# A change to a kernel

A Trainium2 kernel in raw Bass. Each change is traced through the code before it is run; then its result is given, and at the end why.

## The inputs

From the reference program:

~~~python
D_MODEL = 1024
BATCH = 1
SEQ = 1024
DEPTH = 2
DEC_BATCH = 1
DEC_SEQ = 32
PAST_LEN = 256
CHUNK = 64
QBLOCK = 128
HEAD_DIM = 64
N_RET = 6
N_FOX = 6
N_DIFF = 6
DIFF_QK = HEAD_DIM // 2
RET_W = N_RET * HEAD_DIM
FOX_W = N_FOX * HEAD_DIM
DIFF_W = N_DIFF * HEAD_DIM
MIX_W = RET_W + FOX_W + DIFF_W
IN_W = 4 * RET_W + 3 * FOX_W + N_FOX + 3 * DIFF_W
D_FF = 4 * D_MODEL
ROPE_THETA = 10000.0
EPS = 1e-6
FORGET_BIAS = 3.0
kernel_name = 'hybrid_streaming_encoder_step'
_drawn_inputs = setup_inputs
def setup_inputs(seed: int = 0) -> dict:
    key = jax.random.key(seed)
    ks = jax.random.split(key, 32)
    f32 = jnp.float32
    def nrm(k, shape, scale):
        return jax.random.normal(k, shape, f32) * scale
    return {
        'x_prompt': nrm(ks[0], (BATCH, SEQ, D_MODEL), 1.0),
        'x_sample': nrm(ks[1], (DEC_BATCH, DEC_SEQ, D_MODEL), 1.0),
        'cache_fox_k': nrm(ks[2], (DEPTH, DEC_BATCH, PAST_LEN, N_FOX, HEAD_DIM), 1.0),
        'cache_fox_v': nrm(ks[3], (DEPTH, DEC_BATCH, PAST_LEN, N_FOX, HEAD_DIM), 1.0),
        'cache_fox_logf': jax.nn.log_sigmoid(nrm(ks[4], (DEPTH, DEC_BATCH, PAST_LEN, N_FOX), 1.0) + FORGET_BIAS),
        'cache_diff_k': nrm(ks[5], (DEPTH, DEC_BATCH, PAST_LEN, N_DIFF, HEAD_DIM), 1.0),
        'cache_diff_v': nrm(ks[6], (DEPTH, DEC_BATCH, PAST_LEN, N_DIFF, HEAD_DIM), 1.0),
        'state_ret': nrm(ks[7], (DEPTH, DEC_BATCH, N_RET, HEAD_DIM, HEAD_DIM), 0.5),
        'c_prompt': nrm(ks[8], (BATCH, D_MODEL), 1.0),
        'c_sample': nrm(ks[9], (DEC_BATCH, D_MODEL), 1.0),
        'norm1_g': 1.0 + nrm(ks[10], (DEPTH, D_MODEL), 0.05),
        'norm2_g': 1.0 + nrm(ks[11], (DEPTH, D_MODEL), 0.05),
        'w_ada': nrm(ks[12], (DEPTH, D_MODEL, 6 * D_MODEL), D_MODEL ** -0.5),
        'b_ada': nrm(ks[13], (DEPTH, 6 * D_MODEL), 0.02),
        'w_in': nrm(ks[14], (DEPTH, D_MODEL, IN_W), D_MODEL ** -0.5),
        'b_forget': FORGET_BIAS + nrm(ks[15], (DEPTH, N_FOX), 0.1),
        'ret_norm_g': 1.0 + nrm(ks[16], (DEPTH, RET_W), 0.05),
        'ret_norm_b': nrm(ks[17], (DEPTH, RET_W), 0.02),
        'lam_q1': nrm(ks[18], (DEPTH, DIFF_QK), 0.1),
        'lam_k1': nrm(ks[19], (DEPTH, DIFF_QK), 0.1),
        'lam_q2': nrm(ks[20], (DEPTH, DIFF_QK), 0.1),
        'lam_k2': nrm(ks[21], (DEPTH, DIFF_QK), 0.1),
        'diff_norm_g': 1.0 + nrm(ks[22], (DEPTH, DIFF_W), 0.05),
        'w_out': nrm(ks[23], (DEPTH, MIX_W, D_MODEL), MIX_W ** -0.5),
        'w_up': nrm(ks[24], (DEPTH, D_MODEL, D_FF), D_MODEL ** -0.5),
        'w_down': nrm(ks[25], (DEPTH, D_FF, D_MODEL), D_FF ** -0.5),
        'final_g': 1.0 + nrm(ks[26], (D_MODEL,), 0.05),
    }
def setup_inputs(seed=0):
    import zlib
    import numpy as np
    out = dict(_drawn_inputs(seed))
    spreads = {}
    factors = {'cache_fox_logf': 12.008,
     'ret_norm_g': 3.54,
     'ret_norm_b': 8.0,
     'lam_q1': 3.147,
     'lam_q2': 2.898,
     'lam_k2': 5.83,
     'diff_norm_g': 2.706}
    for name, (base, spread) in spreads.items():
        noise = np.random.default_rng([zlib.crc32(name.encode()), seed]).standard_normal(out[name].shape)
        drawn = base * np.exp(spread * noise) if base else spread * noise
        out[name] = __import__('jax').numpy.asarray(drawn.astype(out[name].dtype))
    for name, factor in factors.items():
        out[name] = (out[name] * factor).astype(out[name].dtype)
    return out
~~~

## The kernel

This version passes the check below. Parts that the changes do not touch are left out, as marked.

~~~python
import numpy as np
import concourse.bass as bass
import concourse.mybir as mybir
D, FF, L = 1024, 4096, 2
TP, TS, PAST, CHUNK = 1024, 32, 256, 64
T = TP + TS
KB = D // 128
HD, PAIRS = 64, 3
GW = 352
GROUPS = T // GW
QT = 9
NKEY = T + PAST
# ... lines 13 to 19 left out
OUT1_BASE = 38
# ... lines 21 to 47 left out
PRODUCTS = key_products()
NP = len(PRODUCTS)
# ... lines 50 to 54 left out
DIFFS, FOXES = 12, 6
COMPS = DIFFS + FOXES
SLOTS = COMPS * NP
def component(u):
    return (2, u // 4, u % 4) if u < DIFFS else (1, (u - DIFFS) // 2, (u - DIFFS) % 2)
# ... lines 60 to 62 left out
def first_of(p):
    return 4 * p if p < 3 else DIFFS + 2 * (p - 3)
def last_of(p):
    return 4 * p + 3 if p < 3 else DIFFS + 2 * (p - 3) + 1
# ... lines 67 to 75 left out
ROW_LEAD, TURN_LAG = 8, 2
def ring_table():
    at = []
    for u in range(COMPS):
        for r in range(NR):
            at.append((NP * (u - 1) + r - ROW_LEAD, 0, "row", u, r))
        at.append((NP * (u - 1) + NR - 1 - ROW_LEAD + TURN_LAG, 1, "turn", u, 0))
    for j in range(3):
        for g in range(GROUPS):
            at.append((NP * (4 * j + 4) + 12, 2, "mean", j, g))
    for i in range(24):
        at.append((NP * DIFFS + 23 + i, 3, "out", i, 0))
    return sorted(at)
RING = ring_table()
NRING = len(RING)
FIRST_SLOT = RING[0][0]
# ... lines 92 to 97 stand in the diff
def loads_after(u):
    return {0: [6], 1: [7], 2: [8], 3: [9], 4: [10], 5: [11], 7: [12], 9: [13], 11: [14], 12: [15], 13: [16],
            14: [17]}.get(u, [])
STACK_DMAS = {2: 7, 1: 9}
def stacked(u):
    return sum(16 * STACK_DMAS[component(v)[0]] for v in range(u % 6, u + 1, 6))
STACKED = [stacked(12 + z) for z in range(6)]
P_ITEMS = 54
SLOT_OF = ([2, 0, 1, 1] * PAIRS + [0, 1, 0, 1] + [0, 1, 2, 3, 0, 1, 2, 0, 3] * 2 + [1, 2, 0, 1] + [2, 0, 1, 2])
class Chain:
    def __init__(self, eng, sem):
        self.eng, self.sem, self.k = eng, sem, 0
    def mark(self, ins):
        ins.then_inc(self.sem, 1)
        self.k += 1
        return self.k
    def link(self, ins):
        self.eng.wait_ge(self.sem, self.mark(ins))
# ... lines 116 to 123 left out
def build(nc, I, O):
# ... lines 125 to 169 left out
    vec = sb("vec", [128, L, 3, 3])
# ... lines 171 to 185 left out
    mix_hi, e = at("mix_hi", [128, PAIRS * T], F32R, region_a)
    mix_lo, region_b = at("mix_lo", [128, PAIRS * T], F32R, e)
# ... lines 188 to 240 left out
    za = [None, None]
    za[0], e = at("za0", [128, T], F32, e)
    za[1], e = at("za1", [128, T], F32, e)
    zb, e = at("zb", [128, T], F32, e)
    z_sq, e = at("z_sq", [128, T], F32, e)
# ... lines 246 to 254 left out
    def S(name):
        return nc.alloc_semaphore(name)
    passed, const_in, x_in, layer_in, act_self, dve_self, pool_hi = S("passed"), S("const_in"), S("x_in"), S("layer_in"), S("act_self"), S("dve_self"), S("pool_hi")
    pool_self = S("pool_self")
    act_done, dve_done = S("act_done"), S("dve_done")
    ada_in = [S(f"ada_in{i}") for i in range(ADA_SLOTS)]
    raw_in = [S("raw_in0"), S("raw_in1")]
    raw_used, w_ready, w_used = S("raw_used"), S("w_ready"), S("w_used")
    cond_exp, cond_ready = S("cond_exp"), S("cond_ready")
    ada_done, ada_part, mod_ps, mod_kept = S("ada_done"), S("ada_part"), S("mod_ps"), S("mod_kept")
    lam_dot, lam_exp = S("lam_dot"), S("lam_exp")
    sq_ready, sq_ready_dve, sq_used, rb_ready, tn_ready, hi_ready, lo_ready = [
        S(n) for n in ("sq_ready", "sq_ready_dve", "sq_used", "rb_ready", "tn_ready", "hi_ready", "lo_ready")]
    up_ps, up_relu, up_hi, up_lo, down_ps, down_kept, sq_kept = [
        S(n) for n in ("up_ps", "up_relu", "up_hi", "up_lo", "down_ps", "down_kept", "sq_kept")]
    out_ps, out_kept = S("out_ps"), S("out_kept")
    y_ready, y_out = S("y_ready"), S("y_out")
    f_ps, f_kept, f_sums, f_split, f_ln, f_z, f_log, f_turned, f_tok, f_cum, f_rows, f_wsplit, f_in, f_cache, f_out = [
        S(n) for n in ("f_ps", "f_kept", "f_sums", "f_split", "f_ln", "f_z", "f_log", "f_turned", "f_tok", "f_cum", "f_rows", "f_wsplit", "f_in",
                       "f_cache", "f_out")]
    M = [{n: S(f"ret_{n}") for n in (
        "proj", "qk_kept", "v_kept", "turned", "qkT_kept", "o_ps", "o_kept", "stat", "rstd", "normed", "mix_turned",
        "mix_hi_kept", "mix_lo_kept", "u_ps", "state_kept", "s_ps", "s_kept", "gate_ps", "gate_exp", "gate_kept", "y_pre",
        "y_gated", "decay_in", "state_in", "state_out")}]
    rows_in, rope_in, p_ps, p_kept, rot_in, rot_c, qk32, qk_hi, qk_lo, ck_in = [
        S(n) for n in ("rows_in", "rope_in", "p_ps", "p_kept", "rot_in", "rot_c", "qk32", "qk_hi", "qk_lo", "ck_in")]
    q_out, k_out = [S(f"q_out{p}") for p in range(6)], [S(f"k_out{p}") for p in range(6)]
    v_out = [S("v_out0"), S("v_out1")]
    stk_in = [S(f"stk_in{z}") for z in range(6)]
# ... lines 284 to 290 stand in the diff
    LAYER = [[(ada_bias[:, li], "b_ada"), (norm_g[:, li], "norm_g"), (vec[:, li], "vec"), (bias_f[:, li:li + 1], "b_forget"),
              (lam_v[:, li], "lam"), (lam_c[:, li], "c_lam")] for li in range(L)]
    def settle(e):
        e.sem_inc(passed, 1)
    def from_layer(name, li):
        src = I[name][ds(li, 1)]
        dims = "abcdef"[:len(src.shape) - 1]
        return src.rearrange(f"o {' '.join(dims)} -> (o {dims[0]}) {' '.join(dims[1:])}")
    def pair_ap(a, n):
        src = a[ds(n, 1)]
        dims = "abcdef"[:len(src.shape) - 1]
        return src.rearrange(f"o {' '.join(dims)} -> (o {dims[0]}) {' '.join(dims[1:])}")
    def begin(e, li, p):
        e.wait_ge(act_done, li * PHASES + (p + PRIME))
        e.wait_ge(dve_done, li * PHASES + (p + PRIME))
    PASSES = [(w_hi, 0), (w_lo, 0), (w_hi, 1)]
    def unit_passes(slot):
# ... lines 308 to 310 left out
    with nc.Block() as block:
        @block.sync
        def _(sp):
# ... lines 314 to 325 left out
            def stack_load(li, u):
# ... lines 327 to 340 left out
                else:
                    f, r = 2 * ((u - DIFFS) % 3), slice(64 * a, 64 * a + 64)
# ... lines 343 to 361 left out
            def row_load(li, u):
                m = component(u)[0]
                q = qb_[u % 6] if m == 2 else qb_[2 * ((u - DIFFS) % 3) + 1]
                r0 = 96 if m == 2 else 66
                sp.wait_ge(r_used, li * NRING + RING_INDEX["turn", u, 0] + 1)
# ... lines 367 to 369 left out
            def attend(li):
# ... lines 371 to 384 left out
                for u in range(COMPS):
                    if u + 1 < COMPS:
                        row_load(li, u + 1)
                    for w in loads_after(u):
                        sp.wait_ge(st, li * SLOTS + (u + 1) * NP)
# ... lines 390 to 392 left out
                        if w == DIFFS:
                            sp.wait_ge(f_rows, (li + 1) * 32)
                        stack_load(li, w)
                    for p in range(2, 6):
                        if u == last_of(p - 2) + 1:
                            sp.wait_ge(pv, li * SLOTS + u * NP)
# ... lines 399 to 403 left out
            for li in range(L):
                for u in range(OUT1_BASE + 1):
# ... lines 406 to 417 left out
        def _(pool):
            pool.sem_inc(raw_used, PRIME - 1)
            def split(li, u, uc, slot, width, used):
                pool.wait_ge(raw_in[uc % 2], (li * (NU // 2) + (u - uc % 2) // 2 + 1 if isinstance(u, int) else u) * 16)
                pool.wait_ge(w_used, used)
                settle(pool)
                hi, lo = (w3_hi[:], w3_lo[:]) if slot == 3 else (w_hi[:, slot, 0:width], w_lo[:, slot, 0:width])
                pool.tensor_copy(hi, raw[:, uc % 2, 0:width]).then_inc(pool_hi, 1)
                pool.wait_ge(pool_hi, 1)
                pool.sem_clear(pool_hi)
                pool.tensor_tensor(lo, raw[:, uc % 2, 0:width], hi.bitcast(F32), ALU.subtract).then_inc(w_ready, 1)
                pool.wait_ge(w_ready, li * NU + u + 1 if isinstance(u, int) else used_after[0])
                pool.sem_inc(raw_used, 1)
            def values_framed(li):
                pool.wait_ge(p_ps, (li + 1) * P_ITEMS)
                pool.memset(vb[0][:, :, 1, :], 1.0).then_inc(ones_set, 1)
# ... lines 434 to 461 stand in the diff
                w = ada_w[:, u % ADA_SLOTS, :]
                if u:
                    pool.wait_ge(ada_done, g * (2 * KB) + (2 * u + 2 * ADA_SLOTS))
                for q in range(2):
                    settle(pool)
                    last = pool.tensor_scalar(ada_acc[:, 1 if u else 0, q, :], w, cond[:, u, q:q + 1], None, ALU.mult)
                    last.then_inc(ada_part if u else ada_done, 1)
                for q in range(2 if u else 0):
                    pool.wait_ge(ada_part, ((li - 1) * ADA_CHUNKS + f) * (2 * KB - 2) + (2 * (u - 1) + q + 1))
                    settle(pool)
                    pool.tensor_tensor(ada_acc[:, 0, q, :], ada_acc[:, 0, q, :], ada_acc[:, 1, q, :],
                                       ALU.add).then_inc(ada_done, 1)
            used_after = [None]
            pool_own = Chain(pool, pool_self)
            link = pool_own.link
            for li in range(L):
                for u, slot in enumerate(SLOT_OF):
                    before = [v for v in range(u) if SLOT_OF[v] == slot]
                    last = before[-1] + 1 if before else 16 if slot == 3 else 0
                    if u == OUT2_BASE + 3:
# ... lines 482 to 490 stand in the diff
                with pool.Fori(0, MLP_CHUNKS) as f:
                    for u in range(8):
                        used_after[0] = f * 8 + (li * NU + MLP_BASE + u + 1)
                        split(li, f * 4 + (li * (NU // 2) + MLP_BASE // 2 + u // 2 + 1), u % 2, u % 2, UNIT,
                              f * 8 + (li * NU + MLP_BASE + u))
                        if li + 1 < L:
                            if u == 0:
                                pool.wait_ge(mod_ps, f + (li + 1) * ADA_CHUNKS)
                            ada_unit(li + 1, f, u)
        @block.tensor
        def _(pe):
            mm = nc.tensor.matmul
            turn = nc.tensor.transpose
            pe.sem_inc(w_used, 1)
            pe.sem_inc(sq_used, SQS)
            pe.wait_ge(const_in, 16 * len(CONSTS))
# ... lines 507 to 526 left out
            def pairs(li):
                s = M[0]
                settle(pe)
                with pe.Fori(0, PAIRS) as j:
# ... lines 531 to 545 left out
                    for t in range(QT):
# ... lines 547 to 552 left out
                        for k in range(KB):
                            for w, low in PASSES:
                                last = mm(ps[0:r, 6 + t % 2, 0:384], (h_lo if low else h_hi)[:, k * T + 128 * t:k * T + 128 * t + r],
                                          w[:, :, k * 128:(k + 1) * 128],
                                          start=(k == 0 and w is w_hi and not low), stop=(k == KB - 1 and low == 1))
# ... lines 558 to 574 left out
            def retention(s, n, ub):
# ... lines 576 to 585 left out
                for g in range(GROUPS):
                    for k in range(KB):
                        for w, low in PASSES:
                            last = mm(ps[:, GATE_BANK[g], 0:GW], w[:, 1, k * 128:(k + 1) * 128],
                                      (h_lo if low else h_hi)[:, k * T + g * GW:k * T + (g + 1) * GW],
                                      start=(k == 0 and w is w_hi and not low), stop=(k == KB - 1 and low == 1))
# ... lines 592 to 626 left out
            def out_tile(m, i, w_of, dst, k_groups):
                b, g = divmod(i, 3)
                for k in k_groups:
                    for y, (w, low) in enumerate(w_of):
                        last = mm(dst, w[:, k * 256 + b % 2 * 128:k * 256 + b % 2 * 128 + 128],
                                  (mix_lo if low else mix_hi)[:, k * T + g * GW:k * T + (g + 1) * GW],
                                  start=(k == 0 and y == 0), stop=(k == 2 and y == 2))
                return last
            def out_proj(m, li):
                begin(pe, li, OUT1 if m else OUT0)
                c, u0 = li * 2 + m, OUT1_BASE if m else RET_OUT
                if m:
                    pe.wait_ge(mixed, li * 6 + 6)
# ... lines 640 to 649 left out
            def forget_sums(li):
                pe.wait_ge(f_wsplit, li + 1)
                for g in range(GROUPS):
                    if g == 2:
                        pe.wait_ge(f_kept, li * 3 + 1)
                    for k in range(KB):
                        for w, low in ((wf_hi, 0), (wf_lo, 0), (wf_hi, 1)):
                            last = mm(ps[:, 6 + g % 2, 0:GW], w[:, 6 * k:6 * k + 128],
                                      (h_lo if low else h_hi)[:, k * T + g * GW:k * T + (g + 1) * GW],
                                      start=(k == 0 and w is wf_hi and not low), stop=(k == KB - 1 and low == 1))
# ... lines 660 to 685 left out
            def project(li):
# ... lines 687 to 692 left out
                def values(m):
                    pe.wait_ge(w_ready, li * NU + u[0] + 3)
                    for t in range(QT):
                        r, bank = rows(t), bank_free()
                        for k in range(KB):
                            for w, low in PASSES:
                                last = mm(ps[0:r, bank, 0:384], (h_lo if low else h_hi)[:, k * T + 128 * t:k * T + 128 * t + r],
                                          w[:, :, k * 128:(k + 1) * 128],
                                          start=(k == 0 and w is w_hi and not low), stop=(k == KB - 1 and low == 1))
# ... lines 702 to 709 left out
                def unit(released):
                    passes = unit_passes(SLOT_OF[u[0]])
                    pe.wait_ge(w_ready, li * NU + u[0] + 1)
                    for g in range(GROUPS):
                        bank = bank_free()
                        for k in range(KB):
                            for y, (w, low) in enumerate(passes):
                                last = mm(ps[:, bank, 0:GW], w[:, k * 128:(k + 1) * 128],
                                          (h_lo if low else h_hi)[:, k * T + g * GW:k * T + (g + 1) * GW],
# ... lines 719 to 732 left out
            def attend(li):
                pe.wait_ge(p_kept, (li + 1) * P_ITEMS)
                done_st, done_r, done_pv = li * SLOTS, li * NRING, li * SLOTS
                def operands(u, shifted):
                    if u < DIFFS:
                        return [(kb[u % 6], qb_[u % 6], 98 if shifted else 96)]
                    f = 2 * ((u - DIFFS) % 3)
                    return [(kb[f], qb_[f], 128), (kb[f + 1], qb_[f + 1], 68 if shifted else 66)]
                def score(s):
                    u, i = divmod(s, NP)
# ... lines 743 to 746 left out
                    if s >= 3:
                        pe.wait_ge(exped, li * (COMPS * EXPS) + exps_until(s - 3))
                    elif li:
                        pe.wait_ge(exped, li * (COMPS * EXPS))
# ... lines 751 to 763 left out
                def weigh(s):
                    u, i = divmod(s, NP)
                    qb, q0, w, keys, diagonal, first, end = PRODUCTS[i]
                    a = component(u)[2]
                    h, p = a if u >= DIFFS else a // 2, pair_of(u)
                    if s == NP * first_of(p):
                        pe.wait_ge(v_in[p % 2], li * 288 + (p // 2 + 1) * 96)
                        pe.wait_ge(ones_set, li * 2 + p % 2 + 1)
                    if first and u + ORDER_OF[qb]:
                        pe.wait_ge(blocked, li * (3 * COMPS) + [3 * u - 1, 3 * u, 3 * u + 1][qb])
                    pe.wait_ge(exped, li * (COMPS * EXPS) + exps_until(s))
# ... lines 775 to 780 left out
                def ring(q, what, u, r):
                    bank = 3 + q % 3
                    if q >= 3:
                        pe.wait_ge(r_used, done_r + q - 2)
# ... lines 785 to 798 left out
                    elif what == "turn":
                        pe.wait_ge(parts, li * COMPS + u + 1)
                        last = mm(ps[0:18, bank, 0:128], nm_parts[:].rearrange("p y t -> p (y t)"), ident[:], start=True, stop=True)
                    elif what == "mean":
                        if r == 0:
                            pe.wait_ge(z_squared, li * 3 + u + 1)
                        last = mm(ps[:, bank, 0:GW], head_mean[:], z_sq[:, r * GW:(r + 1) * GW], start=True, stop=True)
                    else:
                        if u == 0:
                            pe.wait_ge(mixed, li * 6 + 3)
# ... lines 809 to 815 left out
                for s in range(FIRST_SLOT, SLOTS):
# ... lines 817 to 822 left out
                    if s == OUT2_DONE:
                        pe.wait_ge(r_ps, done_r + RING_INDEX["out", 23, 0] + 1)
                        pe.sem_inc(w_used, 1)
            def mlp(li):
                settle(pe)
                with pe.Fori(0, MLP_CHUNKS) as f:
                    n = li * MLP_CHUNKS + f
                    ub = li * NU + f * 8 + MLP_BASE
                    for b in range(FB):
                        pe.wait_ge(w_ready, ub + (b + 1))
                        for g in range(GROUPS):
# ... lines 834 to 840 left out
                            for k in range(KB):
                                for w, low in PASSES:
                                    last = mm(ps[:, i % 6, 0:GW], w[:, b % 2, k * 128:(k + 1) * 128],
                                              (h_lo if low else h_hi)[:, k * T + g * GW:k * T + (g + 1) * GW],
                                              start=(k == 0 and w is w_hi and not low), stop=(k == KB - 1 and low == 1))
# ... lines 846 to 849 left out
                    for b in range(4):
                        pe.wait_ge(w_ready, ub + (b + 5))
                        for o in range(2):
                            for g in range(GROUPS):
# ... lines 854 to 860 left out
                                for k in range(FB):
                                    for w, low in PASSES:
                                        last = mm(ps[:, i % 6, 0:GW], w[:, b % 2, k * 256 + o * 128:k * 256 + o * 128 + 128],
                                                  (act_lo if low else act_hi)[:, k * T + g * GW:k * T + (g + 1) * GW],
                                                  start=(k == 0 and w is w_hi and not low), stop=(k == FB - 1 and low == 1))
# ... lines 866 to 890 left out
        def _(act):
            own_ = Chain(act, act_self)
            A = nc.scalar.activation
            eps, one, zero = consts[:, 0:1], consts[:, 1:2], consts[:, 2:3]
# ... lines 895 to 908 left out
            A(cond_e[:], cond[:], ACT.Exp, scale=-1.0, bias=zero).then_inc(cond_exp, 1)
# ... lines 910 to 913 left out
            def ada(li):
                begin(act, li, 0)
                if li == 0:
                    act.wait_ge(lam_dot, 2 * L)
                    A(lam_e[:], lam_s[:], ACT.Exp, bias=zero).then_inc(lam_exp, 1)
                done()
            def square(c, g, k):
                act.wait_ge(sq_used, c * 24 + (g * KB + k + 1))
                A(sq[:, (g * KB + k) % SQS, :], x[:, k * T + g * GW:k * T + (g + 1) * GW], ACT.Square,
                  bias=zero).then_inc(sq_ready, 1)
            def root(c, g):
                act.wait_ge(sq_used, c * 24 + ((g + 1) * KB + SQS))
                own_.link(A(rb[:, g % 2, :], ps[:, g, 0:GW], ACT.Ln, bias=eps))
                A(rb[:, g % 2, :], rb[:, g % 2, :], ACT.Exp, bias=zero, scale=-0.5).then_inc(rb_ready, 1)
            def norm(li, c, which, p):
# ... lines 929 to 935 left out
                for g in range(GROUPS):
# ... lines 937 to 939 left out
                    for k in range(KB):
                        act.wait_ge(tn_ready, c * 24 + (g * KB + k + 1))
                        for a, b, q in segments(g):
                            last = A(h_hi[:, k * T + a:k * T + b], tn[:, k % 2, a - g * GW:b - g * GW], ACT.Identity,
                                     bias=mod_of[li][:, shift + k, q:q + 1])
# ... lines 945 to 948 left out
            def pairs(li):
# ... lines 950 to 952 left out
                with act.Fori(0, PAIRS) as j:
                    n = li * PAIRS + j
                    def turned(t):
                        r, c0 = rows(t), 128 * t
                        act.wait_ge(s["turned"], n * 9 + (t + 1))
                        A(qT[:, c0:c0 + r], ps[:, 4 + t % 2, 0:r], ACT.Copy)
                        A(kT[:, c0:c0 + r], ps[:, 4 + t % 2, 128:128 + r], ACT.Copy).then_inc(s["qkT_kept"], 1)
                    for t in range(QT):
# ... lines 961 to 966 left out
                        A(v_tok[0:r, t, 0:3:2, :], ps[0:r, 6 + t % 2, 256:384].rearrange("p (h d) -> p h d", h=2),
                          ACT.Copy).then_inc(s["v_kept"], 1)
# ... lines 969 to 971 left out
                    for g in range(GROUPS):
                        act.wait_ge(s["gate_ps"], n * 3 + (g + 1))
                        z = gate[:, g * GW:(g + 1) * GW]
                        own_.link(A(z, ps[:, GATE_BANK[g], 0:GW], ACT.Exp, bias=zero, scale=-1.0))
                        own_.link(A(z, z, ACT.Ln, bias=one))
                        A(z, z, ACT.Exp, bias=zero, scale=-1.0).then_inc(s["gate_exp"], 1)
# ... lines 978 to 981 left out
                    own_.link(A(st2[:], st1[:], ACT.Ln, bias=eps, scale=1.0 / HD))
                    A(st2[:], st2[:], ACT.Exp, bias=zero, scale=-0.5).then_inc(s["rstd"], 1)
                    for i, (bank, c0, w) in enumerate(((4, 0, 512), (5, 512, 512), (3, 1024, 32))):
                        act.wait_ge(s["mix_turned"], n * 3 + (i + 1))
                        settle(act)
                        A(sq_r[:, c0:c0 + w], ps[:, bank, 0:w], ACT.Identity, bias=vec[:, li, 1, ds(j, 1)],
                          scale=vec[:, li, 0, ds(j, 1)]).then_inc(s["y_pre"], 1)
                        act.wait_ge(s["y_gated"], n * 3 + (i + 1))
                        A(mix_hi[:, ds(j * T + c0, w)], sq_r[:, c0:c0 + w], ACT.Copy).then_inc(s["mix_hi_kept"], 1)
# ... lines 991 to 993 left out
            def forget(li):
# ... lines 995 to 999 left out
                own_.link(A(fe[:], fe[:], ACT.Exp, bias=zero[0:6], scale=-1.0))
                table_set(LN_FINE)
                A(fe[:], fe[:], ACT.Ln, bias=one[0:6]).then_inc(f_ln, 1)
# ... lines 1003 to 1011 left out
            def project(li):
# ... lines 1013 to 1015 left out
                def evict(dst, width, r, scale):
                    act.wait_ge(p_ps, item[0] + 1)
                    A(dst, ps[0:r, item[0] % 6, 0:width], ACT.Copy, scale=scale).then_inc(p_kept, 1)
                    item[0] += 1
                def finish(n):
# ... lines 1021 to 1031 left out
                    A(hi32[y][:, 0:w], out32[y][:, 0:w], ACT.Copy).then_inc(qk_hi, 1)
# ... lines 1033 to 1092 left out
            def attend(li):
                ex, bl, pw = li * (COMPS * EXPS), li * (3 * COMPS), li * SLOTS
                act.wait_ge(v_out[0], (li + 1) * 128)
                def exps(s):
                    u, i = divmod(s, NP)
# ... lines 1098 to 1101 left out
                    if qb < 2:
                        A(pT[:, s % 3, 0:w], ps[:, s % 3, 0:w], ACT.Exp, bias=zero).then_inc(exped, 1)
                    else:
                        A(pT[0:TS, s % 3, 0:TS], ps[0:TS, s % 3, 0:TS], ACT.Exp, bias=zero[0:TS]).then_inc(exped, 1)
                        A(pT[:, s % 3, TS:3 * TS], ps[:, s % 3, TS:3 * TS], ACT.Exp, bias=zero).then_inc(exped, 1)
                def inverse(u, qb):
                    a = component(u)[2]
                    h = a if u >= DIFFS else a // 2
                    act.wait_ge(pv, pw + u * NP + LAST_OF[qb] + 1)
                    if u:
                        act.wait_ge(blocked, bl + 3 * (u - 1) + ORDER_OF[qb] + 1)
                    c0, w = BLOCK_COLS[qb]
                    d = inv[64 * h:64 * h + 64, c0:c0 + w]
                    own_.link(A(d, ps[64 - 64 * h:128 - 64 * h, BLOCK_BANK[qb], 0:w], ACT.Ln, bias=zero[0:64]))
                    A(d, d, ACT.Exp, bias=zero[64 * h:64 * h + 64], scale=-1.0).then_inc(inverted, 1)
                def rstd(j):
# ... lines 1118 to 1126 stand in the diff
                        inverse(u, 2)
                    if i == 2 and u:
                        inverse(u - 1, 1)
# ... lines 1130 to 1135 stand in the diff
                settle(act)
                with act.Fori(0, MLP_CHUNKS) as f:
                    n = li * MLP_CHUNKS + f
                    for b in range(FB):
                        for g in range(GROUPS):
                            i = b * 3 + g
                            act.wait_ge(up_ps, n * 12 + (i + 1))
                            if i >= 2:
                                act.wait_ge(sq_kept, n * 12 + (i - 1))
                            else:
                                act.wait_ge(up_lo, n * 12 + 1)
                            A(relu_b[:, i % 2, :], ps[:, i % 6, 0:GW], ACT.Relu, bias=zero).then_inc(up_relu, 1)
                            act.wait_ge(up_relu, n * 12 + (i + 1))
                            A(act_hi[:, b * T + g * GW:b * T + (g + 1) * GW], relu_b[:, i % 2, :], ACT.Square,
                              bias=zero).then_inc(up_hi, 1)
                done()
# ... lines 1152 to 1184 left out
        def _(dve):
            v = nc.vector
            own_ = Chain(dve, dve_self)
            link = own_.link
# ... lines 1189 to 1198 left out
            link(v.tensor_scalar(cond_e[:], cond_e[:], 1.0, None, ALU.add))
            link(v.reciprocal(cond_e[:], cond_e[:]))
            v.tensor_tensor(cond[:], cond[:], cond_e[:], ALU.mult).then_inc(cond_ready, 1)
# ... lines 1202 to 1206 left out
            def ada_unit(li, f, u, buf):
                g = li * ADA_CHUNKS + f
                dve.wait_ge(ada_in[u % ADA_SLOTS], (g * (KB // ADA_SLOTS) + (u // ADA_SLOTS + 1)) * 16)
                for q in range(2):
                    w, acc = ada_w[:, u % ADA_SLOTS, :], ada_acc[:, buf, q, :]
                    if u:
                        dve.wait_ge(ada_done, g * (2 * KB) + (2 * (u - 1) + q + 1 + 2 * ADA_SLOTS))
                        v.scalar_tensor_tensor(acc, w, cond[:, u, q:q + 1], acc, ALU.mult, ALU.add).then_inc(ada_done, 1)
                    else:
                        v.tensor_scalar(acc, w, cond[:, u, q:q + 1], None, ALU.mult).then_inc(ada_done, 1)
            def ada_kept(li, f):
# ... lines 1218 to 1220 left out
                v.tensor_tensor(mod_of[li][:, f * n:(f + 1) * n, :] if isinstance(f, int) else mod_of[li][:, ds(f * n, n), :],
                                ps[:, 7, 0:2 * n].rearrange("p (b s) -> p b s", b=n),
                                (ada_bias[:, li, f * n:(f + 1) * n] if isinstance(f, int) else ada_bias[:, li, ds(f * n, n)])
                                .unsqueeze(2).to_broadcast([128, n, 2]), ALU.add).then_inc(mod_kept, 1)
            def lambdas():
                for li in range(L):
                    for i in range(2):
                        v.tensor_tensor_reduce(lam_p[:], lam_v[:, li, 2 * i, :], lam_v[:, li, 2 * i + 1, :], 1.0, 0.0, ALU.mult,
                                               ALU.add, lam_s[:, li, i:i + 1]).then_inc(lam_dot, 1)
                        dve.wait_ge(lam_dot, li * 2 + (i + 1))
                    own_.mark(v.tensor_scalar(vec[:, li, 2, :], vec[:, li, 2, :], lam_c[:, li, 1:2], None, ALU.mult))
                dve.wait_ge(lam_exp, 1)
                for li in range(L):
                    link(v.tensor_tensor(lam_n[:, li:li + 1], lam_e[:, li, 1:2], lam_e[:, li, 0:1], ALU.subtract))
                    link(v.tensor_tensor(lam_n[:, li:li + 1], lam_n[:, li:li + 1], lam_c[:, li, 0:1], ALU.subtract))
            def ada(li):
# ... lines 1237 to 1249 left out
                for w in range(2):
                    own_.mark(v.scalar_tensor_tensor(scale_in[:, li, w, :, :], mod_of[li][:, 24 * w + 8:24 * w + 16, :], 1.0,
                                                     norm_g[:, li, w, :].unsqueeze(2).to_broadcast([128, KB, 2]),
                                                     ALU.add, ALU.mult))
                done()
            def square(c, k):
                dve.wait_ge(sq_used, c * 24 + (k + 1))
                v.tensor_tensor(sq[:, k % SQS, :], x[:, k * T:k * T + GW], x[:, k * T:k * T + GW],
                                ALU.mult).then_inc(sq_ready_dve, 1)
            def norm(li, c, which, p):
# ... lines 1260 to 1264 left out
                def scaled(i):
                    g, k = divmod(i, KB)
                    if k == 0:
                        dve.wait_ge(rb_ready, c * 3 + (g + 1))
                    if i >= 2:
                        dve.wait_ge(hi_ready, c * 24 + (i - 1))
                        dve.wait_ge(lo_ready, c * 24 + (i - 1))
                    for a, b, q in segments(g):
                        last = v.scalar_tensor_tensor(tn[:, k % 2, a - g * GW:b - g * GW], x[:, k * T + a:k * T + b],
                                                      scale_in[:, li, which, k, q:q + 1], rb[:, g % 2, a - g * GW:b - g * GW],
                                                      ALU.mult, ALU.mult)
                    last.then_inc(tn_ready, 1)
                scaled(0)
                for i in range(24):
                    g, k = divmod(i, KB)
                    if i + 1 < 24:
                        scaled(i + 1)
                    dve.wait_ge(hi_ready, c * 24 + (i + 1))
                    for a, b, q in segments(g):
                        last = v.scalar_tensor_tensor(h_lo[:, k * T + a:k * T + b], tn[:, k % 2, a - g * GW:b - g * GW],
                                                      mod_of[li][:, shift + k, q:q + 1], h_hi[:, k * T + a:k * T + b].bitcast(F32),
                                                      ALU.add, ALU.subtract)
# ... lines 1287 to 1289 left out
            def rotate(t, bank):
# ... lines 1291 to 1302 left out
                own_.mark(v.tensor_tensor(both[:, :, 0, :], src[:, :, 0, :], cos, ALU.mult))
                own_.mark(v.tensor_tensor(both[:, :, 1, :], src[:, :, 1, :], cos, ALU.mult))
                own_.mark(v.tensor_tensor(t2, src[:, :, 1, :], sin, ALU.mult))
                link(v.tensor_tensor(t1, src[:, :, 0, :], sin, ALU.mult))
                own_.mark(v.tensor_tensor(dst[:, :, 0, :], both[:, :, 0, :], t2, ALU.subtract))
                return v.tensor_tensor(dst[:, :, 1, :], both[:, :, 1, :], t1, ALU.add)
            def pairs(li):
# ... lines 1310 to 1315 left out
                with dve.Fori(0, PAIRS) as j:
                    n = li * PAIRS + j
                    for t in range(QT):
# ... lines 1319 to 1321 left out
                        link(rotate(t, 6 + t % 2))
                        for h in range(2):
                            last = v.tensor_scalar(o_tok[0:r, t, 64 * h:64 * h + 64],
                                                   qk_tok[0:r, t % 2, 128 + 64 * h:192 + 64 * h],
                                                   kw_t[0:r, t // 8, ds(j * 2 + h, 1)], None, ALU.mult)
# ... lines 1327 to 1331 left out
            def retention(s, n, j):
# ... lines 1333 to 1336 left out
                own_.mark(v.scalar_tensor_tensor(states[:, 18, :], states[:, 17, :], cd_t[:, 1, ds(j, 1)], ps[:, 2, 0:64],
                                                 ALU.mult, ALU.add))
                for c in range(16):
                    last = v.scalar_tensor_tensor(states[:, c + 1, :], states[:, c, :], cd_t[:, 0, ds(j, 1)],
                                                  ps[:, c % 2, 64 * (c // 2):64 * (c // 2) + 64], ALU.mult, ALU.add)
                    if c < 15:
                        link(last)
                last.then_inc(s["state_kept"], 1)
                for g in range(GROUPS):
                    z = gate[:, g * GW:(g + 1) * GW]
                    dve.wait_ge(s["gate_exp"], n * 3 + (g + 1))
                    v.tensor_tensor(z, z, ps[:, GATE_BANK[g], 0:GW], ALU.mult).then_inc(s["gate_kept"], 1)
                def decayed(i):
# ... lines 1350 to 1354 left out
                    v.tensor_tensor(s_mix[0:r, i % 2, 0:r], ps[0:r, 4 + i % 2, 0:r], decay[0:r, h, 0:r],
                                    ALU.mult).then_inc(s["s_kept"], 1)
                decayed(0)
                for i in range(18):
# ... lines 1359 to 1363 left out
                    v.tensor_scalar(o_tok[0:r, t, 64 * h:64 * h + 64], ps[0:r, 6 + i % 2, 0:64],
                                    qw_t[0:r, ds(j * 2 + h, 1)], None, ALU.mult).then_inc(s["o_kept"], 1)
            def post(s, n, j, li):
# ... lines 1367 to 1369 left out
                link(v.tensor_reduce(st3[:], o, AX.X, ALU.add))
                link(v.tensor_scalar(st3[:], st3[:], 1.0 / HD, None, ALU.mult))
                link(v.tensor_tensor(o, o, st3[:].unsqueeze(2).to_broadcast([128, 18, 64]), ALU.subtract))
                link(v.tensor_tensor(sqs, o, o, ALU.mult))
                v.tensor_reduce(st1[:], sqs, AX.X, ALU.add).then_inc(s["stat"], 1)
                dve.wait_ge(s["rstd"], n + 1)
                v.tensor_tensor(o, o, st2[:].unsqueeze(2).to_broadcast([128, 18, 64]), ALU.mult).then_inc(s["normed"], 1)
                for i, (bank, c0, w) in enumerate(((4, 0, 512), (5, 512, 512), (3, 1024, 32))):
# ... lines 1378 to 1381 left out
                    v.tensor_tensor(y, y, gate[:, c0:c0 + w], ALU.mult).then_inc(s["y_gated"], 1)
                    dve.wait_ge(s["mix_hi_kept"], n * 3 + (i + 2))
                    v.tensor_tensor(mix_lo[:, ds(j * T + c0, w)], y, mix_hi[:, ds(j * T + c0, w)].bitcast(F32),
                                    ALU.subtract).then_inc(s["mix_lo_kept"], 1)
            def residual(i, o, g, gain, out_sem, bank=None):
                bank = i % 6 if bank is None else bank
                for a, b, q in segments(g):
                    xs = x[:, o + a:o + b] if isinstance(o, int) else x[:, ds(o + a, b - a)]
                    gs = gain(q)
                    last = v.scalar_tensor_tensor(xs, ps[:, bank, a - g * GW:b - g * GW], gs, xs, ALU.mult, ALU.add)
# ... lines 1392 to 1400 left out
            def forget(li):
                dve.wait_ge(f_in, (li + 1) * 48)
                link(v.tensor_copy(wf_hi[:], wf_raw[:]))
                v.tensor_tensor(wf_lo[:], wf_raw[:], wf_hi[:].bitcast(F32), ALU.subtract).then_inc(f_wsplit, 1)
                for g in range(GROUPS):
                    dve.wait_ge(f_ps, li * 3 + g + 1)
                    v.tensor_scalar(fz[:, g * GW:(g + 1) * GW], ps[0:6, 6 + g % 2, 0:GW], bias_f[:, li:li + 1], None,
                                    ALU.add).then_inc(f_kept, 1)
                dve.wait_ge(f_kept, li * 3 + 3)
                v.scalar_tensor_tensor(fe[:], fz[:], -1.0, fz[:], ALU.mult, ALU.max).then_inc(f_z, 1)
                dve.wait_ge(f_z, li + 1)
                link(v.tensor_scalar(fz[:], fz[:], 0.0, None, ALU.min))
                dve.wait_ge(f_ln, li + 1)
                v.tensor_tensor(fz[:], fz[:], fe[:], ALU.subtract).then_inc(f_log, 1)
# ... lines 1415 to 1425 left out
                link(v.tensor_copy(cum_hi[:], cum[:]))
                v.tensor_tensor(cum_lo[:], cum[:], cum_hi[:].bitcast(F32), ALU.subtract).then_inc(f_split, 1)
            def project(li):
# ... lines 1429 to 1431 left out
                for n in range(12):
                    p, y = divmod(n, 2)
                    if n < 6:
# ... lines 1435 to 1441 left out
                        v.tensor_tensor(out, straight[:], rope_t[:, 0, :], ALU.mult).then_inc(rot_c, 1)
                        dve.wait_ge(rot_in, (li * 6 + n + 1) * 128)
                        link(v.tensor_tensor(crossed[:], crossed[:], rope_t[:, 1, :], ALU.mult))
                        dve.wait_ge(rot_c, li * 6 + n + 1)
                        v.tensor_tensor(out, out, crossed[:], ALU.add).then_inc(qk32, 1)
# ... lines 1447 to 1451 left out
                    v.tensor_tensor(lo32[y][:, 0:w], out32[y][:, 0:w], hi32[y][:, 0:w].bitcast(F32),
                                    ALU.subtract).then_inc(qk_lo, 1)
                done()
            def attend(li):
                bl = li * (3 * COMPS)
                def ring(q, what, u, r):
                    bank = 3 + q % 3
                    dve.wait_ge(r_ps, li * NRING + q + 1)
# ... lines 1460 to 1467 left out
                    elif what == "mean":
                        last = v.tensor_scalar(z_sq[:, r * GW:(r + 1) * GW], ps[:, bank, 0:GW], consts[:, 0:1], None, ALU.add)
                    else:
                        b, g = divmod(u, 3)
                        residual(u, b * T, g, lambda c: mod_of[li][:, 16 + b, c:c + 1], r_used, bank)
                    if what != "out":
                        last.then_inc(r_used, 1)
                    if what == "row" and r == NR - 1:
                        dve.wait_ge(r_used, li * NRING + q + 1)
                        link(v.tensor_tensor(nm[:], pm[:, 0, :], pm[:, 1, :], ALU.min))
                        link(v.tensor_copy(nm_hi[:], nm[:]))
                        own_.mark(v.tensor_copy(nm_parts[:, 0, :], nm_hi[:].bitcast(F32)))
                        v.tensor_tensor(nm_parts[:, 1, :], nm[:], nm_hi[:].bitcast(F32), ALU.subtract).then_inc(parts, 1)
                def block(u, qb):
                    m, j, a = component(u)
                    h, p = a if m == 1 else a // 2, pair_of(u)
                    dst = zb if m == 2 and a % 2 else za[p % 2]
                    if a == 0 and qb == 0 and (p >= 2 or li):
                        dve.wait_ge(mixed, li * 6 + p - 1)
                    if m == 2 and a == 1 and qb == 0 and (j or li):
                        dve.wait_ge(lam_added, li * 3 + j)
                    if u == 0 and qb == 0:
                        dve.wait_ge(q_out[5], (li + 1) * 32)
                        dve.wait_ge(k_out[5], (li + 1) * 48)
                    dve.wait_ge(inverted, bl + 3 * u + ORDER_OF[qb] + 1)
                    c0, w = BLOCK_COLS[qb]
# ... lines 1494 to 1504 stand in the diff
                            block(u - 1, 2)
                        if i == 3 and u:
# ... lines 1507 to 1512 stand in the diff
                settle(dve)
                with dve.Fori(0, MLP_CHUNKS) as f:
                    n = li * MLP_CHUNKS + f
                    for b in range(FB):
                        for g in range(GROUPS):
                            i = b * 3 + g
                            dve.wait_ge(up_relu, n * 12 + (i + 1))
                            v.tensor_tensor(sq_b[:, i % 2, :], relu_b[:, i % 2, :], relu_b[:, i % 2, :],
                                            ALU.mult).then_inc(sq_kept, 1)
                            dve.wait_ge(sq_kept, n * 12 + (i + 1))
                            dve.wait_ge(up_hi, n * 12 + (i + 1))
                            c0 = b * T + g * GW
                            v.tensor_tensor(act_lo[:, c0:c0 + GW], sq_b[:, i % 2, :], act_hi[:, c0:c0 + GW].bitcast(F32),
                                            ALU.subtract).then_inc(up_lo, 1)
                    dve.wait_ge(up_lo, n * 12 + 13)
                    for i in range(24):
# ... lines 1529 to 1548 left out
            for g in range(GROUPS):
                dve.wait_ge(rb_ready, 2 * L * 3 + g + 1)
                for k in range(KB):
                    xs = x[:, k * T + g * GW:k * T + (g + 1) * GW]
                    v.scalar_tensor_tensor(xs, xs, final_g[:, k:k + 1], rb[:, g % 2, :], ALU.mult, ALU.mult).then_inc(
# ... lines 1554 to 1591 left out
def laid_out(i):
# ... lines 1593 to 1624 left out
    a["vec"] = c(np.stack([blocks(i[n]) for n in ("ret_norm_g", "ret_norm_b", "diff_norm_g")], 2))
# ... lines 1626 to 1667 left out
~~~

## The check

Each version is built for the chip and then run in the instruction-level simulator with its race detector on. The run must end, and the outputs must be finite and agree with the reference within bounds. A version can fail by a data race, a semaphore race, a deadlock, NaN or inf, wrong values, a read of memory that it has not written, or a refusal by the build. The simulator fills memory that was never written with NaN and refuses most reads of bytes that still belong to an earlier tile.

## Change 1, to the kernel above

~~~diff
--- before.py
+++ after.py
@@ -92,6 +92,7 @@
 RING_AT = {s: [(q, e[2], e[3], e[4]) for q, e in enumerate(RING) if e[0] == s] for s in range(FIRST_SLOT, SLOTS)}
 RING_INDEX = {(e[2], e[3], e[4]): q for q, e in enumerate(RING)}
 OUT2_DONE = RING[RING_INDEX["out", 23, 0]][0] + 2
+HIGH_AT = [NP * 5 + 8, NP * 9 + 8, NP * 13 + 8, OUT2_DONE + 1, NP * 16 + 6]
 EXPS = NP + 1
 def exps_until(s):
     return s // NP * EXPS + s % NP + 1 + (s % NP >= SAMPLE_AT)
@@ -284,7 +285,8 @@
     v_in, nm_in = [S("v_in0"), S("v_in1")], [S("nm_in0"), S("nm_in1")]
     ones_set, r_ps, r_used, parts, st, exped, pv, inverted, blocked = [
         S(n) for n in ("ones_set", "r_ps", "r_used", "parts", "st", "exped", "pv", "inverted", "blocked")]
-    lam_added, z_squared, rstd_kept, mixed = [S(n) for n in ("lam_added", "z_squared", "rstd_kept", "mixed")]
+    lam_added, z_squared, rstd_kept, z_scaled, mix_high, mixed = [
+        S(n) for n in ("lam_added", "z_squared", "rstd_kept", "z_scaled", "mix_high", "mixed")]
     CONSTS = [(ident[:], "c_ident"), (mean_of[:], "c_mean"), (ident_bf[:], "c_ident_bf"), (mask_bf[:], "c_mask"),
               (head_mean[:], "c_head_mean"), (rope_r[:], "c_rope_r"), (kw_t[:], "c_kw"), (qw_t[:], "c_qw"),
               (cd_t[:], "c_cd"), (consts[:], "c_consts"), (final_g[:], "final_g"), (cond[:], "c")]
@@ -434,28 +436,11 @@
                 pool.wait_ge(q_out[5], (li + 1) * 32)
                 pool.wait_ge(k_out[5], (li + 1) * 48)
                 pool.memset(vb[1][:, :, 1, :], 1.0).then_inc(ones_set, 1)
-            def kept(li, p, j):
-                z = za[p % 2]
-                link(pool.tensor_copy(mix_hi[:, j * T:(j + 1) * T], z[:]))
-                pool.tensor_tensor(mix_lo[:, j * T:(j + 1) * T], z[:], mix_hi[:, j * T:(j + 1) * T].bitcast(F32),
-                                   ALU.subtract).then_inc(mixed, 1)
             def combined(li, j):
-                z, g = za[j % 2], vec[:, li, 2, j:j + 1]
+                z = za[j % 2]
                 pool.wait_ge(blocked, li * (3 * COMPS) + 3 * (4 * j + 4))
                 link(pool.tensor_scalar(zb[:], zb[:], lam_n[:, li:li + 1], None, ALU.mult))
-                ins = pool.tensor_tensor(z[:], z[:], zb[:], ALU.add)
-                ins.then_inc(lam_added, 1)
-                pool.wait_ge(lam_added, li * 3 + j + 1)
-                pool.tensor_tensor(z_sq[:], z[:], z[:], ALU.mult).then_inc(z_squared, 1)
-                link(pool.tensor_scalar(z[:], z[:], g, None, ALU.mult))
-                pool.wait_ge(rstd_kept, li * 3 + j + 1)
-                link(pool.tensor_tensor(z[:], z[:], z_sq[:], ALU.mult))
-                kept(li, j, j)
-            def fox_kept(li, j):
-                pool.wait_ge(blocked, li * (3 * COMPS) + 3 * (DIFFS + 2 * j + 2))
-                if j == 0:
-                    pool.wait_ge(r_used, li * NRING + RING_INDEX["out", 23, 0] + 1)
-                kept(li, 3 + j, j)
+                pool.tensor_tensor(z[:], z[:], zb[:], ALU.add).then_inc(lam_added, 1)
             def ada_unit(li, f, u):
                 g = li * ADA_CHUNKS + f
                 pool.wait_ge(ada_in[u % ADA_SLOTS], (g * (KB // ADA_SLOTS) + (u // ADA_SLOTS + 1)) * 16)
@@ -482,9 +467,6 @@
                         values_framed(li)
                         for j in range(3):
                             combined(li, j)
-                    if u >= OUT1_BASE + 2:
-                        for j in ((0,) if u == OUT1_BASE + 2 else (1, 2)):
-                            fox_kept(li, j)
                     split(li, u, u, slot, UNIT, li * NU + (last + 1))
                 pool_own.restart(settle)
                 settle(pool)
@@ -1118,9 +1100,24 @@
                     act.wait_ge(r_used, li * NRING + RING_INDEX["mean", j, 2] + 1)
                     own_.link(A(z_sq[:], z_sq[:], ACT.Ln, bias=zero))
                     A(z_sq[:], z_sq[:], ACT.Exp, bias=zero, scale=-0.5).then_inc(rstd_kept, 1)
+                def squared(j):
+                    act.wait_ge(lam_added, li * 3 + j + 1)
+                    A(z_sq[:], za[j % 2][:], ACT.Square, bias=zero).then_inc(z_squared, 1)
+                def high(p):
+                    if p < 3:
+                        act.wait_ge(z_scaled, li * 3 + p + 1)
+                    else:
+                        act.wait_ge(blocked, bl + 3 * (last_of(p) + 1))
+                        if p == 3:
+                            act.wait_ge(r_used, li * NRING + RING_INDEX["out", 23, 0] + 1)
+                    A(mix_hi[:, p % 3 * T:(p % 3 + 1) * T], za[p % 2][:], ACT.Copy).then_inc(mix_high, 1)
                 for s in range(SLOTS):
                     u, i = divmod(s, NP)
                     exps(s)
+                    if s in HIGH_AT:
+                        high(HIGH_AT.index(s))
+                    if i == 9 and u in (4, 8, 12):
+                        squared((u - 4) // 4)
                     if i == 7:
                         inverse(u, 0)
                     if i == 12:
@@ -1130,6 +1127,7 @@
                     if i == 4 and u in (5, 9, 13):
                         rstd((u - 5) // 4)
                 inverse(COMPS - 1, 1)
+                high(5)
                 done()
             def mlp(li):
                 begin(act, li, MLP)
@@ -1494,11 +1492,25 @@
                     v.tensor_tensor(dst[64 * h:64 * h + 64, c0:c0 + w],
                                     ps[64 * h:64 * h + 64, BLOCK_BANK[qb], 0:w],
                                     inv[64 * h:64 * h + 64, c0:c0 + w], ALU.mult).then_inc(blocked, 1)
+                def scaled(j):
+                    z = za[j % 2]
+                    dve.wait_ge(rstd_kept, li * 3 + j + 1)
+                    v.scalar_tensor_tensor(z[:], z[:], vec[:, li, 2, j:j + 1], z_sq[:], ALU.mult,
+                                           ALU.mult).then_inc(z_scaled, 1)
+                def low(p):
+                    dve.wait_ge(mix_high, li * 6 + p + 1)
+                    cols = slice(p % 3 * T, (p % 3 + 1) * T)
+                    v.tensor_tensor(mix_lo[:, cols], za[p % 2][:], mix_hi[:, cols].bitcast(F32),
+                                    ALU.subtract).then_inc(mixed, 1)
                 for s in range(FIRST_SLOT, SLOTS):
                     for q, what, u, r in RING_AT[s]:
                         ring(q, what, u, r)
                     if s >= 0:
                         u, i = divmod(s, NP)
+                        if s - 2 in HIGH_AT:
+                            low(HIGH_AT.index(s - 2))
+                        if i == 6 and u in (5, 9, 13):
+                            scaled((u - 5) // 4)
                         if i == 8:
                             block(u, 0)
                         if i == 0 and u:
@@ -1507,6 +1519,7 @@
                             block(u - 1, 1)
                 block(COMPS - 1, 2)
                 block(COMPS - 1, 1)
+                low(5)
                 done()
             def mlp(li):
                 begin(dve, li, MLP)
~~~

### Trace

1. Hunks in the diff's order:
   - `HIGH_AT` is new: five slot numbers at which `high` runs.
   - Semaphores `z_scaled` and `mix_high` are new.
   - Pool loses `kept`, `fox_kept` and most of `combined`. It keeps the `zb` scaling and the add into `za`, which increments `lam_added`. The split loop loses its `fox_kept` calls.
   - ScalarE gains `squared` (`za` to `z_sq`, `z_squared`) and `high` (`za` to `mix_hi`, `mix_high`), plus `high(5)` at the end.
   - VectorE gains `scaled` (`za` times `vec` times `z_sq`, `z_scaled`) and `low` (`mix_lo`, `mixed`), plus `low(5)` at the end. `low(p)` sits at slot `HIGH_AT[p] + 2`, after that slot's ring items.

2. Size of `NP`. `key_products` is left out. ScalarE runs `if i == 12: inverse(u, 2)` with `i` from `divmod(s, NP)`, and VectorE's `block(u, 2)` waits on `inverted` for each component. So `i` reaches 12 and `NP >= 13`. With `NP = 13` the list is 73, 125, 177, 12*13+49 = 205 and 16*13+6 = 214. It ascends, and `SLOTS` is 234. The index p therefore matches the counts `mix_high >= p + 1` and `mixed` = p + 1.

3. Pool's remainder. `combined(j)` waits for `blocked` 12, 24 and 36, which are the last blocks of components 3, 7 and 11. The `zb` scaling is linked before the add. The next writer of `zb` is a block with `a == 1`, which waits `lam_added`. The removed `mixed` wait target is now produced only by `low`. Nothing is open here.

4. `squared(0)` on ScalarE, slot 4*13+9 = 61. It waits `lam_added >= 1`, which needs `blocked >= 12`, met by `block(3, 1)` at VectorE slot 55. The `mean` items stand at slot 4*13+12 = 64, and PE waits `z_squared >= 1` there. VectorE needs those products at its slot 64, and ScalarE's 61 needs nothing later from VectorE. For j = 2: `squared` at 165, means at 168, `block(11, 1)` at 159. Each producer stands earlier.

5. Is `z_sq` overwritten too early? `rstd(0)` at slot 69 waits the third mean's `r_used`. `scaled(0)` at slot 71 waits `rstd_kept >= 1`. The next `squared(1)` waits `lam_added >= 2`, which follows `blocked >= 24`, incremented by VectorE long after `scaled(0)`. PE's reads of `z_sq` end before the mean outputs are consumed. This order is closed.

6. Legality. `scaled` takes `[128, T]` F32 in SBUF with a `[128, 1]` pointer scalar from `vec`, and both tensor inputs start at partition 0. `low` subtracts an F32 view of `mix_hi`, as Pool did. `high` is a ScalarE Copy into F32R, as in `pairs`. `vec` is adjusted by the VectorE prelude. These operands are acceptable.

7. `high` and its inputs. `high(0)` at 73 waits `z_scaled >= 1`, produced at slot 71. `high(1)` at 125 is met by `scaled(1)` at 9*13+6 = 123. `high(2)` at 177 is met by `scaled(2)` at 13*13+6 = 175. `high(3)` at 205 waits `blocked >= 42`, met at 14*13+3 = 185, and the residual of out 23, at slot 156+46 = 202. `high(4)` at 214 waits `blocked >= 48`, met at 16*13+3 = 211. `high(5)` follows `inverse(17, 1)`, and VectorE's `block(17, 1)` precedes `low(5)`. All producers come first.

8. Reuse of `za`. `block` waits `mixed >= p - 1`. p = 2 starts at 8*13+8 = 112 and needs `low(0)` at 75. p = 3 starts at 164 and needs `low(1)` at 127. p = 4 starts at 190 and needs `low(2)` at 179. p = 5 starts at 216 and needs `low(3)` at 207. VectorE runs all four earlier in its own program.

9. The second reader of `mixed` is PE's ring: for `"out"` with `u == 0` it executes `pe.wait_ge(mixed, li * 6 + 3)`. Does `low(2)`, which brings `mixed` to 3, run early enough? Ring table: `at.append((NP * DIFFS + 23 + i, 3, "out", i, 0))`, so out 0 is at slot 12*13+23 = 179. `low(2)` is at slot 13*13+8+2 = 179 as well.

10. Order inside VectorE's slot 179. The loop first runs `for q, what, u, r in RING_AT[s]: ring(q, what, u, r)`. Only afterwards does `if s - 2 in HIGH_AT: low(...)` follow. `ring` starts with `dve.wait_ge(r_ps, li * NRING + q + 1)` for every kind, out 0 included. The residual of out 0 therefore blocks VectorE until PE has produced out 0.

11. Can PE produce out 0 without `low(2)`? Its wait is `mixed >= 3` in layer 0. Up to this point `mixed` holds 2, from `low(0)` and `low(1)`. Pool's increments were removed with `kept`, and the only visible increments are in `low`. Previously Pool produced the third one on its own stream, so VectorE's wait for out 0 did not hold it back. Now VectorE waits `r_ps`, PE waits `mixed`, and the increment of `mixed` stands behind VectorE's wait.

12. Does another `NP` escape? The cycle needs 13*NP + 10 >= 12*NP + 23, that is `NP >= 13`. Equality counts, because ring items come first. Step 2 gives `NP >= 13`, so larger values only put `low(2)` later. For `NP = 14`, out 0 is at 191 and `low(2)` at 192.

13. Remaining place: `out_proj` waits `mixed >= li * 6 + 6`, met by `low(5)` before VectorE's `done()`. It is in order but never reached.

14. Weighing. No race or unwritten read appeared in the new accesses before layer 0 slot 179. The circular wait between VectorE and PE around `mixed = 3` does not depend on timing: semaphores and program order alone fix it. The forecast is that the kernel stops there in layer 0, with ScalarE and Pool stalling behind.

Verdict before the run: it deadlocks (chance of passing: 4 in 100).

### Result

The version deadlocked.

~~~text
DeadlockException: Deadlock detected!
simulate(): machine quiescent with 17 timeline(s) still parked — deadlock:
  core 0 I-15739: parked on SemWait { wait: SyncWait { sync_type: semaphore, id: 225, ant_name: Some("pv"), wait_mode: sem_ge_imm, wait_value: Some(180), wait_reg: None }, receive_overhead_ns: 4 }
  core 0 I-1593: parked on SemWait { wait: SyncWait { sync_type: semaphore, id: 118, ant_name: Some("w_used"), wait_mode: sem_ge_imm, wait_value: Some(36), wait_reg: None }, receive_overhead_ns: 8 }
  core 0 I-19947: parked on SemWait { wait: SyncWait { sync_type: semaphore, id: 220, ant_name: Some("r_ps"), wait_mode: sem_ge_imm, wait_value: Some(226), wait_reg: None }, receive_overhead_ns: 7 }
[cut]
~~~

## Trying a fix

Steps 9 to 11 found this cycle. With `NP = 13` and likely `NR = 13`, out 0 is ring item 225, so `r_ps` 226 is its VectorE wait, ahead of `low(2)`. `pv` 180 and `w_used` 36 likely stall behind PE. The message is cut.

~~~diff
--- before.py
+++ after.py
@@ -93,5 +93,5 @@
 RING_INDEX = {(e[2], e[3], e[4]): q for q, e in enumerate(RING)}
 OUT2_DONE = RING[RING_INDEX["out", 23, 0]][0] + 2
-HIGH_AT = [NP * 5 + 8, NP * 9 + 8, NP * 13 + 8, OUT2_DONE + 1, NP * 16 + 6]
+HIGH_AT = [NP * 5 + 8, NP * 9 + 8, NP * 13 + 7, OUT2_DONE + 1, NP * 16 + 6]
 EXPS = NP + 1
 def exps_until(s):
~~~

`high(2)` moves to slot 176 and `low(2)` to 178, one slot before out 0 at 179. Its input still comes first: `scaled(2)` is at 175. VectorE's `block(13, 0)` at 177 needs `inverse(13, 0)`, which ScalarE runs after `high(2)`, and likely only products PE has weighed before slot 179. No count or space changes. The remaining risk is a fault in later slots or layer 1 that the stop hid. Chance of passing: 88 in 100.

The patched version passed the check.

The run confirms that the patch cures the fault, though no run of the patched version on a chip is shown. All the moved work stays on ScalarE and VectorE. The patch gives up one slot of slack: `high(2)` now stands one slot after `scaled(2)` instead of two. That `NR` is 13 was a guess at left-out lines, which the pass does not prove. The patch also rests on `NP = 13`, since `key_products` is left out: with `NP = 14` the new `low(2)` would stand at slot 191, the slot of out 0, and the cycle would remain. That PE weighs the needed products before its wait on `mixed` for out 0 was a guess too, but the pass bears it out: otherwise `block(13, 0)` would have held VectorE before `low(2)`, and the patched version would have deadlocked.

## Why change 1 failed

The deciding rule comes from the code: a semaphore increment must not stand, in one engine's program order, behind a wait that depends on it. Before the change the third `mixed` increment came from Pool's `kept`, on a stream that did not wait for out 0, so no such order could arise. A chip would hang too, because the increment can never be issued; no chip run is shown.

The trace in hindsight. The forecast before the first run was right, and steps 9 to 11 decided it. Step 2 rested on the left-out `key_products` and inferred `NP >= 13`; step 12 covered the larger values. The patched version keeps the accesses examined in steps 3 to 8, with `high(2)` and `low(2)` one slot earlier, and the simulator found no fault in them.

To carry over. When work that raises a semaphore moves from an independent engine into the slot loop of an engine that also waits on that semaphore's consumer, compare the slots of the increment and of that wait. If the slots are equal, compare the statement order inside the slot.
